# Compact copies of the normalised activations for the merge-gate products, placed over memory that is dead by then

A Trainium2 kernel in raw Bass, reviewed for correctness before it was run.

## The reference

~~~python
import math
import numpy as np
import jax
import jax.numpy as jnp
from jax import lax
D_MODEL = 2048
BATCH = 1
SEQ = 256
DEPTH = 1
N_META = 16
GRID_W = 64
C_HY = 1024
HY_ORDER = 2
HY_EMB = 33
HY_HID = 64
SHORT_K = 3
C_FN = 1024
FN_GROUPS = 4
C_NA = 1024
NA_HEADS = 16
NA_HEAD_DIM = C_NA // NA_HEADS
NA_KH_MAX = 8
NA_KW = 16
NA_QB = 16
NA_KU = 32
N_BRANCH = 3
EPS = 1e-6
NEG_INF = -1e30
SPLIT_SIZES = ((HY_ORDER + 1) * C_HY, C_HY, C_FN, C_FN, 3 * C_NA, C_NA, N_BRANCH * D_MODEL)
N_IN = sum(SPLIT_SIZES)
kernel_name = 'hybrid_hyena_fnet_natten_encoder'
def rmsnorm(x, g):
    xf = x.astype(jnp.float32)
    y = xf * lax.rsqrt(jnp.mean(xf * xf, axis=-1, keepdims=True) + EPS)
    return (y * g.astype(jnp.float32)).astype(x.dtype)
def short_conv(x, w, b):
    L = x.shape[1]
    p = SHORT_K // 2
    xp = jnp.pad(x, ((0, 0), (p, p), (0, 0)))
    y = xp[:, 0:L] * w[0]
    for j in range(1, SHORT_K):
        y = y + xp[:, j:j + L] * w[j]
    return y + b
def hyena_filters(L, w1, b1, w2, b2, w3, b3, w4, freq, decay):
    f32 = jnp.float32
    t = jnp.linspace(0.0, 1.0, L, dtype=f32)[:, None]
    bands = (HY_EMB - 1) // 2
    w = 2.0 * math.pi * jnp.arange(L, dtype=f32)[:, None] / L
    f = jnp.linspace(1e-4, bands - 1, bands, dtype=f32)[None, :]
    z = jnp.concatenate([t, jnp.cos(f * w), -jnp.sin(f * w)], axis=-1)
    fr = freq.astype(f32)
    h = jnp.sin(fr * (z @ w1.astype(f32) + b1.astype(f32)))
    h = jnp.sin(fr * (h @ w2.astype(f32) + b2.astype(f32)))
    h = jnp.sin(fr * (h @ w3.astype(f32) + b3.astype(f32)))
    h = (h @ w4.astype(f32)).reshape(L, HY_ORDER, 2, C_HY)
    h = h * jnp.exp(-t[:, :, None, None] * jnp.abs(decay.astype(f32)))
    hf = h[:, :, 0]
    hb = h[:, :, 1]
    k = jnp.concatenate([hf, jnp.zeros((1, HY_ORDER, C_HY), f32), hb[1:][::-1]], axis=0)
    return jnp.fft.rfft(k, axis=0)
def fftconv(v, kf, skip):
    L = v.shape[1]
    vf = jnp.fft.rfft(v.astype(jnp.float32), n=2 * L, axis=1)
    y = jnp.fft.irfft(vf * kf[None], n=2 * L, axis=1)[:, :L]
    return y + v.astype(jnp.float32) * skip.astype(jnp.float32)
def hyena_mixer(u, x1, x2, kf, skip):
    z = fftconv(u, kf[:, 0], skip[0])
    z = x1.astype(jnp.float32) * z
    z = fftconv(z, kf[:, 1], skip[1])
    z = x2.astype(jnp.float32) * z
    return z.astype(u.dtype)
def fourier_mixer(xb):
    B, L, C = xb.shape
    xg = xb.astype(jnp.float32).reshape(B, L, FN_GROUPS, C // FN_GROUPS)
    y = jnp.fft.fft2(xg, axes=(1, 3), norm='ortho').real
    return y.reshape(B, L, C).astype(xb.dtype)
def na_tables(rows):
    kh = min(NA_KH_MAX, rows)
    rs = np.clip(np.arange(rows) - kh // 2, 0, rows - kh)
    cs = np.clip(np.arange(GRID_W) - NA_KW // 2, 0, GRID_W - NA_KW)
    ncb = GRID_W // NA_QB
    cu = np.clip(np.arange(ncb) * NA_QB - NA_KW // 2, 0, GRID_W - NA_KU)
    col_idx = cu[:, None] + np.arange(NA_KU)[None, :]
    qcol = np.arange(ncb)[:, None] * NA_QB + np.arange(NA_QB)[None, :]
    kcol = col_idx[:, None, :]
    qcs = cs[qcol][:, :, None]
    mask = (kcol >= qcs) & (kcol < qcs + NA_KW)
    dc_idx = np.clip(kcol - qcol[:, :, None] + NA_KW - 1, 0, 2 * NA_KW - 2)
    return kh, rs, col_idx, mask, dc_idx
def neighborhood_attention(q, k, v, rpb, meta_bias):
    B, Lt, _ = q.shape
    n = Lt - N_META
    rows = n // GRID_W
    kh, rs, col_idx, mask, dc_idx = na_tables(rows)
    H, dh = NA_HEADS, NA_HEAD_DIM
    scale = dh ** -0.5
    f32 = jnp.float32
    def heads(t):
        return t.reshape(B, Lt, H, dh).transpose(0, 2, 1, 3)
    qh, kh_, vh = heads(q), heads(k), heads(v)
    q_m, k_m, v_m = qh[:, :, :N_META], kh_[:, :, :N_META], vh[:, :, :N_META]
    def grid(t):
        return t[:, :, N_META:].reshape(B, H, rows, GRID_W, dh)
    q_g, k_g, v_g = grid(qh), grid(kh_), grid(vh)
    mb = meta_bias.astype(f32)
    rpb32 = rpb.astype(f32)
    s_m = jnp.einsum('bhqd,bhmd->bhqm', q_m, k_m).astype(f32) * scale + mb[None, :, None, :]
    o_m = jnp.einsum('bhqm,bhmd->bhqd', jax.nn.softmax(s_m, axis=-1).astype(v.dtype), v_m)
    ncb = GRID_W // NA_QB
    def row(args):
        q_r, r, r0 = args
        kb = lax.dynamic_slice_in_dim(k_g, r0, kh, axis=2)[:, :, :, col_idx]
        vb = lax.dynamic_slice_in_dim(v_g, r0, kh, axis=2)[:, :, :, col_idx]
        qb = q_r.reshape(B, H, ncb, NA_QB, dh)
        s_g = jnp.einsum('bhnqd,bhrnkd->bhnqrk', qb, kb).astype(f32) * scale
        dr = r0 + jnp.arange(kh, dtype=jnp.int32) - r + (NA_KH_MAX - 1)
        bias = jnp.take(rpb32, dr, axis=1)[:, :, dc_idx]
        s_g = s_g + bias.transpose(0, 2, 3, 1, 4)[None]
        s_g = jnp.where(mask[:, :, None, :], s_g, NEG_INF)
        s_x = jnp.einsum('bhnqd,bhmd->bhnqm', qb, k_m).astype(f32) * scale + mb[None, :, None, None, :]
        s = jnp.concatenate([s_g.reshape(B, H, ncb, NA_QB, kh * NA_KU), s_x], axis=-1)
        p = jax.nn.softmax(s, axis=-1).astype(v.dtype)
        p_g = p[..., :kh * NA_KU].reshape(B, H, ncb, NA_QB, kh, NA_KU)
        p_x = p[..., kh * NA_KU:]
        o = jnp.einsum('bhnqrk,bhrnkd->bhnqd', p_g, vb) + jnp.einsum('bhnqm,bhmd->bhnqd', p_x, v_m)
        return o.reshape(B, H, GRID_W, dh)
    o_rows = lax.map(row, (jnp.moveaxis(q_g, 2, 0), jnp.arange(rows, dtype=jnp.int32),
                           jnp.asarray(rs, dtype=jnp.int32)))
    o_g = jnp.moveaxis(o_rows, 0, 2).reshape(B, H, n, dh)
    o = jnp.concatenate([o_m, o_g], axis=2)
    return o.transpose(0, 2, 1, 3).reshape(B, Lt, C_NA)
def mixer_layer(h, norm_g, w_in, conv_w, conv_b, w1, b1, w2, b2, w3, b3, w4, freq, decay, skip,
                rpb, meta_bias, w_a, w_b, w_c, w_out):
    L = h.shape[1]
    xn = rmsnorm(h, norm_g)
    z = xn @ w_in
    idx = [int(i) for i in np.cumsum(SPLIT_SIZES)[:-1]]
    hy_in, hy_gate, fn_in, fn_gate, qkv, na_gate, merge = jnp.split(z, idx, axis=-1)
    hy_in = short_conv(hy_in, conv_w, conv_b)
    u, x1, x2 = jnp.split(hy_in, HY_ORDER + 1, axis=-1)
    kf = hyena_filters(L, w1, b1, w2, b2, w3, b3, w4, freq, decay)
    y_a = hyena_mixer(u, x1, x2, kf, skip) * jax.nn.silu(hy_gate)
    y_b = fourier_mixer(fn_in) * jax.nn.silu(fn_gate)
    q, k, v = jnp.split(qkv, 3, axis=-1)
    y_c = neighborhood_attention(q, k, v, rpb, meta_bias) * jax.nn.silu(na_gate)
    g_a, g_b, g_c = jnp.split(jax.nn.sigmoid(merge), N_BRANCH, axis=-1)
    m = g_a * (y_a @ w_a) + g_b * (y_b @ w_b) + g_c * (y_c @ w_c)
    return h + m @ w_out
def setup_inputs(seed: int = 0) -> dict:
    key = jax.random.key(seed)
    ks = jax.random.split(key, 24)
    def nrm(k, shape, std):
        return std * jax.random.normal(k, shape, jnp.float32)
    L = SEQ + N_META
    decay0 = jnp.linspace(math.log(1e-2) / 1.5, math.log(1e-2) / 0.3, C_HY, dtype=jnp.float32)
    return {
        'x': nrm(ks[0], (BATCH, SEQ, D_MODEL), 1.0),
        'meta_tokens': nrm(ks[1], (N_META, D_MODEL), 1.0),
        'norm_g': 1.0 + nrm(ks[2], (DEPTH, D_MODEL), 0.02),
        'w_in': nrm(ks[3], (DEPTH, D_MODEL, N_IN), D_MODEL ** -0.5),
        'hy_conv_w': nrm(ks[4], (DEPTH, SHORT_K, (HY_ORDER + 1) * C_HY), SHORT_K ** -0.5),
        'hy_conv_b': nrm(ks[5], (DEPTH, (HY_ORDER + 1) * C_HY), 0.02),
        'hy_flt_w1': nrm(ks[6], (DEPTH, HY_EMB, HY_HID), HY_EMB ** -0.5),
        'hy_flt_b1': nrm(ks[7], (DEPTH, HY_HID), 0.1),
        'hy_flt_w2': nrm(ks[8], (DEPTH, HY_HID, HY_HID), HY_HID ** -0.5),
        'hy_flt_b2': nrm(ks[9], (DEPTH, HY_HID), 0.1),
        'hy_flt_w3': nrm(ks[10], (DEPTH, HY_HID, HY_HID), HY_HID ** -0.5),
        'hy_flt_b3': nrm(ks[11], (DEPTH, HY_HID), 0.1),
        'hy_flt_w4': nrm(ks[12], (DEPTH, HY_HID, HY_ORDER * 2 * C_HY), 0.5 * L ** -0.5),
        'hy_flt_freq': 1.0 + nrm(ks[13], (DEPTH, HY_HID), 0.1),
        'hy_decay': jnp.broadcast_to(decay0, (DEPTH, HY_ORDER, 2, C_HY)) + nrm(ks[14], (DEPTH, HY_ORDER, 2, C_HY), 0.1),
        'hy_skip': nrm(ks[15], (DEPTH, HY_ORDER, C_HY), 0.5),
        'na_rpb': nrm(ks[16], (DEPTH, NA_HEADS, 2 * NA_KH_MAX - 1, 2 * NA_KW - 1), 0.1),
        'na_meta_bias': nrm(ks[17], (DEPTH, NA_HEADS, N_META), 0.1),
        'w_branch_a': nrm(ks[18], (DEPTH, C_HY, D_MODEL), C_HY ** -0.5),
        'w_branch_b': nrm(ks[19], (DEPTH, C_FN, D_MODEL), C_FN ** -0.5),
        'w_branch_c': nrm(ks[20], (DEPTH, C_NA, D_MODEL), C_NA ** -0.5),
        'w_out': nrm(ks[21], (DEPTH, D_MODEL, D_MODEL), D_MODEL ** -0.5),
        'final_g': 1.0 + nrm(ks[22], (D_MODEL,), 0.02),
    }
def reference(x, meta_tokens, norm_g, w_in, hy_conv_w, hy_conv_b, hy_flt_w1, hy_flt_b1, hy_flt_w2,
              hy_flt_b2, hy_flt_w3, hy_flt_b3, hy_flt_w4, hy_flt_freq, hy_decay, hy_skip, na_rpb,
              na_meta_bias, w_branch_a, w_branch_b, w_branch_c, w_out, final_g):
    B = x.shape[0]
    meta = jnp.broadcast_to(meta_tokens[None].astype(x.dtype), (B, N_META, D_MODEL))
    h = jnp.concatenate([meta, x], axis=1)
    for i in range(DEPTH):
        h = mixer_layer(h, norm_g[i], w_in[i], hy_conv_w[i], hy_conv_b[i],
                        hy_flt_w1[i], hy_flt_b1[i], hy_flt_w2[i], hy_flt_b2[i], hy_flt_w3[i], hy_flt_b3[i],
                        hy_flt_w4[i], hy_flt_freq[i], hy_decay[i], hy_skip[i],
                        na_rpb[i], na_meta_bias[i], w_branch_a[i], w_branch_b[i], w_branch_c[i], w_out[i])
    return rmsnorm(h, final_g)[:, N_META:]
_drawn_inputs = setup_inputs
def setup_inputs(seed=0):
    import zlib
    import numpy as np
    out = dict(_drawn_inputs(seed))
    spreads = {}
    factors = {'norm_g': 4.802,
     'hy_conv_b': 3.776,
     'na_rpb': 50.936,
     'na_meta_bias': 173.157,
     'final_g': 22.656}
    for name, (base, spread) in spreads.items():
        noise = np.random.default_rng([zlib.crc32(name.encode()), seed]).standard_normal(out[name].shape)
        drawn = base * np.exp(spread * noise) if base else spread * noise
        out[name] = jnp.asarray(drawn.astype(out[name].dtype))
    for name, factor in factors.items():
        out[name] = (out[name] * factor).astype(out[name].dtype)
    return out
~~~

## The kernel before

This version passed the check below.

Parts that the change does not touch are left out, as marked.

~~~python
from contextlib import ExitStack
import math
import numpy as np
import concourse.bass as bass
from concourse import mybir
F32 = mybir.dt.float32
F32R = mybir.dt.float32r
ALU = mybir.AluOpType
ACT = mybir.ActivationFunctionType
D = 2048
L = 272
NM = 16
NG = L - NM
C = 1024
CC = 256
CH = C // CC
KT = D // 128
EPS = 1e-6
GRID_W = 64
KW = 16
HEADS = 16
HC = HEADS // CH
RPB_R, RPB_C = 15, 31
HID, EMB = 64, 33
FFT_N = 2 * L
HL = L // 2
TOK = [(NM, 128), (NM + 128, 128), (0, NM)]
BLOCKS = [("u", 0, L), ("q", 6 * C, NG), ("k", 7 * C, L), ("v", 8 * C, L), ("x1", C, L), ("x2", 2 * C, NG + 2),
          ("hgate", 3 * C, NG), ("fin", 4 * C, L), ("ngate", 9 * C, NG), ("fgate", 5 * C, NG)]
NBLK = len(BLOCKS)
S1 = 2 * NBLK
EARLY = 4
W2 = CH * S1
WB = 2 * CC
JW = D // WB
S2 = 18
W3 = W2 + JW * S2
NW = W3 + 4 * JW
FK = CC // 2 + 1
STACK = 64 + NM
BRANCHES = (1, 0, 2)
PLACE = (2, 0, 1)
NG_F = 2 * CH
TWO_PI = 2.0 * math.pi
MAGIC = 1.5 * 2.0 ** 23
BT = NM + 6 * GRID_W + NM
RPB_W = 5 * RPB_C + GRID_W
CLAMP = 3.1415925
BLOCK_AT = {name: i for i, (name, _, _) in enumerate(BLOCKS)}
LAST = CH - 1
# ... lines 51 to 56 left out
def blocks_read(c, name):
    before = 2 + c * NBLK + BLOCK_AT[name] + 1
    return before - 1 if c == LAST and name == "ngate" else before
def copies_made(c, name):
    return 1 + c * (NBLK - 2) + ("u", "q", "k", "x1", "x2", "hgate", "ngate", "fgate").index(name) + 1
FPOS = np.concatenate([np.arange(256, L), np.arange(0, 256, 2), np.arange(1, 256, 2)])
FSTACK = 4 * 128 + 8 * NM
FWIDE = FSTACK + 4 * 128 + 2 * NM
# ... lines 65 to 133 left out
def build(nc, x, meta, w_stream, filt_in, sym_in, fch_in, ftok_in, net_in, negt_in, mask_in, ident_in, params_in, w4,
          decay, rpb, mbias, final_g, out):
    y_dram = nc.dram_tensor("branch_y", [3, 128, 2 * CH, NG], F32, kind="Internal").ap()
# ... lines 137 to 150 left out
    w_lo = place("w_lo", [128, 4, 2, 4 * CC], F32R)
    xn_at = at[0]
    xn_hi = place("xn_hi", [128, KT, L], F32R)
    xn_lo = place("xn_lo", [128, KT, L], F32R)
    w_hi = place("w_hi", [128, 2, 2, 4 * CC], F32R)
    mix_at = at[0]
# ... lines 157 to 210 left out
    qk_at = at[0]
    q_two = place("q_two", [128, HC, NG], F32R)
    k_hi = place("k_hi", [128, HC, L + NM], F32R)
    k_lo = place("k_lo", [128, HC, L + NM], F32R)
    qk_end = at[0]
    at[0] = qk_at
    fi_hi = place("fi_hi", [128, 2, L], F32R)
    fi_lo = place("fi_lo", [128, 2, L], F32R)
    fi = place("fi", [128, 2, L])
    gate = place("gate", [128, 2, NG])
    at[0] += 128
    envel = place("envel", [128, 2, 2, CC])
    assert at[0] <= qk_end
    at[0] = qk_end
    u = place("u", [128, 2, L])
    prod = place("prod", [128, 3, 2, CC])
    at[0] = xin_at
    xin = place("xin", [128, 3, D])
    at[0] = attn_at
    net = place("net", [HID, 3 * HID + 4 + L])
    mlpw, zt = net[:, 0:3 * HID + 4], net[0:EMB, 3 * HID + 4:]
    red = place("red", [HID, 4, L])
    hid = place("hid", [HID, L])
    assert at[0] <= attn_end
    at[0] = mix_at
    m_hi = place("m_hi", [128, KT, NG], F32R)
    m_lo = place("m_lo", [128, KT, NG], F32R)
    m_end = at[0]
    at[0] = mix_at
    y_raw = place("y_raw", [128, 3, 2 * CH * NG])
    at[0] = m_end
    yb_hi = place("yb_hi", [128, 3, 2 * CH, NG], F32R)
    yb_lo = place("yb_lo", [128, 3, 2 * CH, NG], F32R)
    mgate = place("mgate", [128, 2, 2, WB])
    msum = place("msum", [128, 2, WB])
    mterm = place("mterm", [128, 2, WB])
    at[0] = xn_at
    h = place("h", [128, 2, D])
    fg = place("fg", [128, D])
    at[0] = m_end
    hg = place("hg", [128, 2, D])
    fsq = place("fsq", [128, 2, JW])
    fjunk = place("fjunk", [128, 2, D])
    CW, CB, SK, NGC = 0, 72, 96, 112
    with ExitStack() as ctx:
        ps = ctx.enter_context(nc.psum_tensor("ps", [128, 8, 512], F32))
        def sem(name):
            return ctx.enter_context(nc.semaphore(name))
        w_landed = [sem(f"w_landed{i}") for i in range(4)]
        hi_done = sem("hi_done")
        lo_done = sem("lo_done")
        half_used = sem("half_used")
        out_mm = sem("out_mm")
        mt_mm = sem("mt_mm")
        x_landed = [sem(f"x_landed{i}") for i in range(3)]
        first_landed = sem("first_landed")
        meta_scaled = sem("meta_scaled")
        ident_landed = sem("ident_landed")
        small_landed = sem("small_landed")
        table_landed = {n: sem(f"{n}_landed") for n in ("filt", "sym", "fch", "ftok")}
        mask_landed = sem("mask_landed")
        w4_landed = sem("w4_landed")
        dec_landed = sem("dec_landed")
        hid_hi = sem("hid_hi")
        hid_done = sem("hid_done")
        w4hi_done = sem("w4hi_done")
        w4lo_done = sem("w4lo_done")
        mlp_mm = sem("mlp_mm")
        mlp_red = sem("mlp_red")
        mlp_sin = sem("mlp_sin")
        x_sq = sem("x_sq")
        eps_set = sem("eps_set")
        x_std = sem("x_std")
# ... lines 284 to 311 left out
        y_full = sem("y_full")
        yhi_done = sem("yhi_done")
        ylo_done = sem("ylo_done")
        inv_mm = sem("inv_mm")
        fold_done = sem("fold_done")
        unfolded = sem("unfolded")
        s_mm = sem("s_mm")
        smax_done = sem("smax_done")
        exp_done = sem("exp_done")
        p_done = sem("p_done")
        pt_mm = sem("pt_mm")
        pt_hi = sem("pt_hi")
        pt_lo = sem("pt_lo")
        pv_mm = sem("pv_mm")
        o_half = sem("o_half")
        o_done = sem("o_done")
        fi_done = sem("fi_done")
        fihi_done = sem("fihi_done")
        n1_mm = sem("n1_mm")
        n1_hi = sem("n1_hi")
        n1_lo = sem("n1_lo")
        n2_mm = sem("n2_mm")
        ya_done = sem("ya_done")
        yb_done = sem("yb_done")
        yc_done = sem("yc_done")
        y_written = sem("y_written")
        b_landed = sem("b_landed")
        b_ready = sem("b_ready")
        y_landed = [sem(f"y_landed{i}") for i in range(3)]
        bhi_done = sem("bhi_done")
        blo_done = sem("blo_done")
        gate_done = sem("gate_done")
        br_read = sem("br_read")
        msum_done = sem("msum_done")
        mhi_done = sem("mhi_done")
        mlo_done = sem("mlo_done")
        h_landed = sem("h_landed")
        h_sum = sem("h_sum")
        hg_done = sem("hg_done")
        f_sq = sem("f_sq")
        f_var = sem("f_var")
        f_std = sem("f_std")
        f_rstd = sem("f_rstd")
        f_done = sem("f_done")
        f1_done = sem("f1_done")
        out_written = sem("out_written")
        pool_link = sem("pool_link")
        zeroed = sem("zeroed")
        dve_link = sem("dve_link")
        block = ctx.enter_context(nc.Block())
        SMALL = 10
        @block.sync
        def _(sp):
            sp.dma_start(net[:, :], net_in).then_inc(first_landed, 16)
            sp.dma_start(xin[0:NM, 2, :], meta).then_inc(x_landed[2], 16)
            sp.dma_start(xin[:, 0, :], x[0:128, :]).then_inc(x_landed[0], 16)
            sp.dma_start(xin[:, 1, :], x[128:256, :]).then_inc(x_landed[1], 16)
            sp.dma_start(ident[:, :], ident_in).then_inc(ident_landed, 16)
            sp.wait_ge(x_landed[1], 16)
            for w in range(4):
                sp.dma_start(raw[:, w, :], w_stream[w]).then_inc(w_landed[w], 16)
            for w in range(4, NW):
                sp.wait_ge(half_used, 2 * (w - 3))
                sp.dma_start(raw[:, w % 4, :], w_stream[w]).then_inc(w_landed[w % 4], 16)
            sp.wait_ge(f_done, 1)
            sp.dma_start(out[0:128, :], hg[:, 0, :]).then_inc(out_written, 16)
            sp.wait_ge(f_done, 2)
            sp.dma_start(out[128:256, 0:D // 2], hg[:, 1, 0:D // 2]).then_inc(out_written, 16)
            sp.wait_ge(out_written, 48)
        @block.gpsimd
        def _(pool):
            pool.dma_start(params[:, :], params_in).then_inc(small_landed, 16)
            pool.dma_start(negt[:, :], negt_in).then_inc(small_landed, 16)
# ... lines 385 to 429 left out
            load_bias_rows(0)
            pool.wait_ge(xt_mm, KT)
            nc.gpsimd.memset(y_hi[0:STACK, 2, :, :].rearrange("p r n -> p (r n)").bitcast(F32), 0.0).then_inc(zeroed, 1)
            load_filter(1)
# ... lines 434 to 436 left out
            def load_y(b, written):
                pool.wait_ge(y_written, written)
                pool.dma_start(y_raw[:, PLACE[b], :], y_dram[BRANCHES[b]].rearrange("p k n -> p (k n)")).then_inc(y_landed[b], 16)
            for c in range(LAST):
                pool.wait_ge(b_ready, c + 1)
                load_bias_rows(c + 1)
# ... lines 443 to 448 left out
                make_bias(c + 1)
            pool.wait_ge(n2_mm, CH)
            pool.wait_ge(h4_mm, 3 * NG_F)
            load_y(0, 16 * (3 * CH - 2))
            store_y(LAST, 0, ya_done)
            pool.wait_ge(inv_mm, 2 * CH)
            load_y(1, 16 * (3 * CH - 1))
            store_y(LAST, 2, yc_done)
            load_y(2, 16 * 3 * CH)
            pool.wait_ge(half_used, 2 * W3)
            for tt in range(2):
                pool.dma_start(h[:, tt, :], x[128 * tt:128 * tt + 128, :]).then_inc(h_landed, 16)
# ... lines 461 to 467 left out
        PAIR, FORMER = pair_of()
        @block.tensor
        def _(pe):
# ... lines 471 to 495 left out
            def make_h4(g, tt):
                p, n = TOK[tt]
                bank = 6 + (tt == 1)
                if tt == 0:
                    pe.wait_ge(w4lo_done, g + 1)
                    if g:
                        pe.wait_ge(k_done, g)
                if tt == 1 and g:
                    pe.wait_ge(kf_evac, g)
                    if g % 2 == 0:
# ... lines 506 to 541 left out
            def proj_slab(w, bank, half, p0):
                for nt in range(2):
                    pe.wait_ge(lo_done, 2 * w + nt + 1)
                    for k in range(8):
                        cols = slice(128 * k, 128 * k + 128)
                        last = three(ps[:, bank + nt, 0:L - p0], w_hi[:, w % 2, nt, cols], w_lo[:, w % 4, nt, cols],
                                     xn_hi[:, 8 * half + k, p0:L], xn_lo[:, 8 * half + k, p0:L], half == 0 and k == 0,
                                     half == 1 and k == 7)
                    last.then_inc(half_used, 1)
            def first_slab():
                for nt in range(2):
                    pe.wait_ge(lo_done, nt + 1)
                    for k in range(8):
                        if nt == 0:
                            pe.wait_ge(xt_lo, k + 1)
                        elif k == 4:
                            turn_x(range(12, KT))
                        cols = slice(128 * k, 128 * k + 128)
                        last = three(ps[:, nt, 0:L], w_hi[:, 0, nt, cols], w_lo[:, 0, nt, cols], xn_hi[:, k, :], xn_lo[:, k, :],
                                     k == 0, False)
                    last.then_inc(half_used, 1)
                    if nt == 0:
                        turn_x(range(8, 12))
# ... lines 565 to 580 left out
            def inverse():
                for i in range(2):
                    for ri in range(2):
# ... lines 584 to 589 left out
                        last = stacked(out_ap, y_hi[0:STACK, 2, ri, 128 * i:128 * i + 128], sym_hi[0:STACK, back:back + HL],
                                       False, True)
                last.then_inc(inv_mm, 1)
            def scores(hh):
                for a in range(2):
# ... lines 595 to 597 left out
                    last = mm(ps[:, 6 + a, 0:L], q_both, k_lo[:, hh, ks], start=False, stop=True)
                last.then_inc(s_mm, 1)
            def turn_p():
                for a in range(2):
# ... lines 602 to 623 left out
            def fnet_tokens():
# ... lines 625 to 632 left out
                last.then_inc(n2_mm, 1)
            def wide_slab(w, pair, a_hi, a_lo, k0, count, p0):
                for kh in range(2):
                    pe.wait_ge(lo_done, 2 * w + kh + 1)
                    for tt in range(2):
                        toks = slice(p0 + 128 * tt, p0 + 128 * tt + 128)
                        for kk in range(2):
                            k = k0 + 2 * kh + kk
                            cols = slice(WB * kk, WB * kk + WB)
                            last = three(ps[:, pair + tt, :], a_hi[:, k, toks], a_lo[:, k, toks], w_hi[:, w % 2, kh, cols],
                                         w_lo[:, w % 4, kh, cols], k == 0, k == count - 1)
                        if tt == 0 and w >= W3 and k == count - 1:
                            last.then_inc(out_mm, 1)
                    last.then_inc(half_used, 1)
            mlp_matmul(0)
            mlp_matmul(1)
# ... lines 649 to 655 left out
            first_slab()
            pe.wait_ge(xt_lo, KT)
            pe.wait_ge(hid_done, 1)
            make_h4(0, 0)
# ... lines 660 to 669 left out
            filter_xy(0)
            for c in range(CH):
                for t in range(S1):
                    name, _, n = BLOCKS[t // 2]
                    if t % 2 == 0:
                        pe.wait_ge(proj_read, 1 + c * NBLK + t // 2 - (c == LAST and name == "fgate"))
                    if c == LAST and name in ("fin", "fgate"):
                        q = t - 14 if name == "fin" else t - 16
                        wide_slab(slab_of(c, t), PAIR["gate", 0, 0], xn_hi, xn_lo, 4 * q, KT, NM)
                    else:
                        proj_slab(slab_of(c, t), 2 * (t // 2 % 2), t % 2, L - n)
# ... lines 681 to 750 left out
                    if t == 15:
# ... lines 752 to 754 left out
                        attend(3)
                    if c < LAST:
                        if t == 16:
                            pe.wait_ge(proj_read, blocks_read(c, "fin"))
# ... lines 759 to 768 left out
                            make_h4(2 * c + 2, 0)
                            make_h4(2 * c + 2, 1)
                        if t == 17:
                            make_h4(2 * c + 2, 2)
                        if t == 19:
                            filter_xy(2 * c + 2)
            def pair_free(kind):
                former = FORMER.get(kind)
                if former is None:
                    if kind == ("branch", 0, 0):
                        pe.wait_ge(unfolded, 2 * CH)
                    elif kind == ("gate", 0, 1):
                        pe.wait_ge(o_done, CH * HC)
                    else:
                        pe.wait_ge(proj_read, NBLK * CH)
                elif former[0] == "gate":
                    pe.wait_ge(gate_done, 3 * former[1] + former[2] + 1)
                elif former[0] == "branch":
                    pe.wait_ge(br_read, 3 * former[1] + former[2] + 1)
                elif former[0] == "turn":
                    pe.wait_ge(mlo_done, former[1] + 1)
                else:
                    pe.wait_ge(h_sum, 2 * former[1] + 2)
                return PAIR[kind]
            def turn_merged(j):
                pair = pair_free(("turn", j))
                pe.wait_ge(msum_done, j + 1)
                for k in range(4):
                    for tt in range(2):
                        last = nc.tensor.transpose(ps[:, pair + k // 2, NG * (k % 2) + 128 * tt:NG * (k % 2) + 128 * tt + 128],
                                                   msum[:, tt, 128 * k:128 * k + 128], ident[:, :])
                last.then_inc(mt_mm, 1)
            w = W2 + 4
            for j in range(JW):
                for b in range(3):
                    pair = PAIR["gate", j, b] if j == b == 0 else pair_free(("gate", j, b))
                    for q in range(4 if j or b else 0):
                        wide_slab(w, pair, xn_hi, xn_lo, 4 * q, KT, NM)
                        w += 1
                        if b == 0 and j and q == 1:
                            turn_merged(j - 1)
                    pair = pair_free(("branch", j, b))
                    pe.wait_ge(blo_done, b + 1)
                    for q in range(2):
                        wide_slab(w, pair, yb_hi[:, b, :, :], yb_lo[:, b, :, :], 4 * q, 8, 0)
                        w += 1
            def last_slabs(pair):
                for tt in range(2):
                    toks = slice(128 * tt, 128 * tt + 128)
                    for q in (2, 3):
                        for kh in range(2):
                            if tt == 0:
                                pe.wait_ge(mlo_done, q + 1)
                                pe.wait_ge(lo_done, 2 * (NW - 4 + q) + kh + 1)
                            for kk in range(2):
                                k = 4 * q + 2 * kh + kk
                                cols = slice(WB * kk, WB * kk + WB)
                                last = three(ps[:, pair + tt, :], m_hi[:, k, toks], m_lo[:, k, toks],
                                             w_hi[:, q % 2, kh, cols], w_lo[:, q, kh, cols], False, k == KT - 1)
                    last.then_inc(out_mm, 1)
            for i in range(JW):
                pair = pair_free(("out", i))
                for q in range(4 if i < JW - 1 else 2):
                    pe.wait_ge(mlo_done, q + 1)
                    wide_slab(w, pair, m_hi, m_lo, 4 * q, KT, 0)
                    w += 1
                    if i == 0 and q == 1:
                        turn_merged(JW - 1)
            last_slabs(pair)
        @block.scalar
        def _(act):
            A = nc.scalar.activation
            def split(w, part):
                act.wait_ge(w_landed[w % 4], (w // 4 + 1) * 16)
                if w > 1:
                    act.wait_ge(half_used, 2 * (w - 2) + part + 1)
                A(w_hi[:, w % 2, part, :], raw[:, w % 4, 1024 * part:1024 * part + 1024], ACT.Copy).then_inc(hi_done, 1)
            def split_both(w):
# ... lines 847 to 862 left out
            def turned_high(ks):
                for k in ks:
                    act.wait_ge(xt_mm, k + 1)
                    A(xn_hi[:, k, :], ps[:, 4 + k % 4, 0:L], ACT.Copy, scale=params[:, NGC + k:NGC + k + 1]).then_inc(xt_hi, 1)
            act.wait_ge(eps_set, 1)
            A(stat[:, 15:16], stat[:, 11:12], ACT.Sin)
# ... lines 869 to 919 left out
            A(hid_s[0:HID, :], hid[:, :], ACT.Copy).then_inc(hid_hi, 1)
            turned_high(range(12, KT))
            split(1, 1)
            act.wait_ge(zeroed, 1)
            def filter_step(c, t, place_):
                at_ = (t, place_)
                if c >= 0:
# ... lines 927 to 943 left out
                    if at_ == (4, 2):
                        keep_x(a)
                if c + 1 < CH:
                    b = 2 * c + 2
                    if at_ == (15, 1):
# ... lines 949 to 959 left out
            def evac(c, name, b):
                bank = bank_of(c, b)
                act.wait_ge(half_used, halves_of(c, b))
                src = ps[:, bank:bank + 2, 0:L]
                src16 = ps[:, bank:bank + 2, 0:NG]
# ... lines 965 to 989 left out
                else:
# ... lines 991 to 993 left out
                    if name == "hgate":
                        act.wait_ge(s_mm, c * HC + HC)
                    ins = A(gate[:, :, :], src16, ACT.Tanh, scale=0.5)
                ins.then_inc(a_ev, 1)
# ... lines 998 to 1007 left out
            def attended(c, hh):
# ... lines 1009 to 1011 left out
                if hh < HC - 1:
                    act.wait_ge(pt_mm, c * HC + hh + 2)
                if c and hh < 2:
                    act.wait_ge(yc_done, c)
                A(o[r, hh // 2, :].rearrange("p (r n) -> p r n", r=4),
# ... lines 1017 to 1033 left out
            def gated(j, b):
                m = 3 * j + b
                act.wait_ge(half_used, 2 * (W2 + S2 * j + 6 * b + 4))
                if m == 1:
                    act.wait_ge(y_written, 48 * CH)
                if m >= 2:
                    act.wait_ge(br_read, m - 1)
                pair = PAIR["gate", j, b]
                A(mgate[:, m % 2, :, :], ps[:, pair:pair + 2, :], ACT.Sigmoid).then_inc(gate_done, 1)
            def channels_high(f, second):
                if not second:
# ... lines 1045 to 1053 left out
            for p in range(EARLY):
# ... lines 1055 to 1061 left out
                if p == 3:
                    act.wait_ge(zeroed, 5)
                    channels_high(0, False)
                    evac(-1, "fgate", 9)
            for c in range(0, CH):
                for t in range(S1):
                    filter_step(c, t, 0)
# ... lines 1069 to 1072 left out
                    if t in (3, 11):
                        turned(c * 3 + (1 if t == 3 else 3), t_hi, uT_hi[:, 0:2, :], uT_hi[:, 2, :], 4, t_mm)
                    if t % 2 and BLOCKS[t // 2][0] != "v" and (c < LAST or t not in (15, 19)):
                        evac(c, BLOCKS[t // 2][0], t // 2)
                    if t == 4:
# ... lines 1078 to 1094 left out
                    if t == 13:
                        spectra(c, (2,), 1)
                    if t == 0 and c == 0:
                        channels_high(0, True)
                    if t in (16, 17) and c < LAST:
                        channels_high(c + 1, t == 17)
                    if c == LAST and t == 18:
                        split_branch(0)
                    if c == LAST and t == 19:
                        gated(0, 0)
            def merged_high(j):
                act.wait_ge(mt_mm, j + 1)
                pair = PAIR["turn", j]
                A(m_hi[:, 4 * j:4 * j + 4, :].rearrange("p k n -> p (k n)"),
                  ps[:, pair:pair + 2, :].rearrange("p a n -> p (a n)"), ACT.Copy).then_inc(mhi_done, 1)
            for j in range(JW):
                for t in range(0 if j else 4, S2):
                    if j == 0 and t in (5, 7):
                        split_branch((t - 3) // 2)
                    split_both(W2 + S2 * j + t + 2)
                    if j and t == 2:
                        merged_high(j - 1)
                    if t % 6 == 3:
# ... lines 1118 to 1123 left out
            for i in range(JW):
                for t in range(4):
                    if i == 0 and t == 1:
                        merged_high(JW - 1)
                    if W3 + 4 * i + t + 2 < NW:
# ... lines 1129 to 1141 left out
        def _(dve):
            V = nc.vector
# ... lines 1144 to 1176 left out
            def turned_low(ks):
                for k in ks:
                    dve.wait_ge(xt_hi, k + 1)
                    V.scalar_tensor_tensor(xn_lo[:, k, :], ps[:, 4 + k % 4, 0:L], params[:, NGC + k:NGC + k + 1],
                                           xn_hi[:, k, :].bitcast(F32), ALU.mult, ALU.subtract).then_inc(xt_lo, 1)
            def weights4_low(g):
                dve.wait_ge(w4hi_done, g + 1)
# ... lines 1184 to 1206 left out
            lo_part(hid_s[HID:2 * HID, :], hid[:, :], hid_s[0:HID, :]).then_inc(hid_done, 1)
            turned_low(range(12, KT))
            def sum_and_difference(g, tt):
                n, m = TOK[tt][1], 3 * g + tt
# ... lines 1211 to 1242 left out
            def filter_step(c, t, place_):
                at_ = (t, place_)
                if c >= 0:
# ... lines 1246 to 1263 left out
                    if at_ == (5, 1):
                        both_bins(a)
                if c + 1 < CH:
                    b = 2 * c + 2
                    if at_ == (15, 2):
# ... lines 1269 to 1280 left out
            def fold_fin(c, src, b):
                dve.wait_ge(half_used, halves_of(c, b))
                mirror = src[:, :, ::-1]
                V.tensor_copy(fi[:, :, NM + 128:L], mirror[:, :, 0:128])
# ... lines 1285 to 1290 left out
            def evac(c, name, b):
# ... lines 1292 to 1294 left out
                if name == "v":
                    dve.wait_ge(half_used, halves_of(c, b))
                    V.tensor_copy(v[:, :, :], src).then_inc(proj_read, 1)
                    return
# ... lines 1299 to 1375 left out
            def biased(c, hh):
                if hh == 0:
                    dve.wait_ge(b_ready, c + 1)
                dve.wait_ge(s_mm, c * HC + hh + 1)
                V.memset(stat[:, 11:12], 0.0)
                for a in range(2):
# ... lines 1382 to 1422 left out
            for p in range(EARLY):
# ... lines 1424 to 1430 left out
                if p == 3:
                    dve.wait_ge(zeroed, 5)
                    channels_low(0, False)
                    evac(-1, "fgate", 9)
            for c in range(0, CH):
                for t in range(S1):
                    filter_step(c, t, 0)
# ... lines 1438 to 1450 left out
                    if t in (3, 11):
                        turned(c * 3 + (1 if t == 3 else 3), t_hi, t_lo, uT_lo[:, :, :], uT_hi[:, 0:2, :], uT_hi[:, 2, :], 4)
                    if t % 2 and (c < LAST or t not in (15, 19)):
                        evac(c, BLOCKS[t // 2][0], t // 2)
                    if t == 0 and c == 0:
                        channels_low(0, True)
                    if t == 1 and c == 0:
                        fourier_gated(0, 2)
                    if t == 4:
                        spectra(c, (0, 1), 0)
                    if t == 5:
                        sum_f(2 * c + 1)
                    if t == 6:
                        spectra(c, (2,), 0)
                    if t in (8, 10, 12, 14):
                        turned(c * HC + (t - 6) // 2, pt_hi, pt_lo, pT_lo[:, :, :], pT_hi[:, :, :], pT_rest, 6, NG, 32)
                    if t in (10, 12, 14):
                        attended(c, (t - 10) // 2)
                    if t == 8:
                        turned_values(c)
                    if t == 9:
                        dve.wait_ge(inv_mm, c * 2 + 1)
                        unfold(c, u, SK, 0)
                        link(V.tensor_tensor(x1[:, :, :], x1[:, :, :], u[:, :, :], ALU.mult))
                        dve.wait_ge(t_mm, c * 3 + 1)
                        fold(x1)
                    if t == 12:
                        spectra(c, (0, 1), 1)
                    if t == 13:
                        spectra(c, (2,), 1)
                    if t == 15:
                        dve.wait_ge(inv_mm, c * 2 + 2)
                        unfold(c, x1, SK + 8, NM)
                        attended(c, 3)
                        link(V.tensor_tensor(u[:, :, NM:L], u[:, :, NM:L], x2[:, :, NM:L], ALU.mult))
                        dve.wait_ge(y_written, c * 48 + 16)
                        V.scalar_tensor_tensor(ystage[:, :, :], u[:, :, NM:L], 0.5, gate[:, :, :], ALU.mult, ALU.mult).then_inc(ya_done, 1)
                    if t in (16, 17) and c < LAST:
                        channels_low(c + 1, t == 17)
                    if t == 17:
                        dve.wait_ge(y_written, c * 48 + 32)
                        dve.wait_ge(proj_read, blocks_read(c, "ngate"))
                        V.scalar_tensor_tensor(ystage[:, :, :], o[:, :, :], 0.5, gate[:, :, :], ALU.mult, ALU.mult).then_inc(yc_done, 1)
                    if t == 19 and c < LAST:
                        fourier_gated(c + 1, blocks_read(c, "fgate"))
                    if t == 18 and c == LAST:
                        split_branch(0)
            def merged_low(j):
                dve.wait_ge(mhi_done, j + 1)
                pair = PAIR["turn", j]
                lo_part(m_lo[:, 4 * j:4 * j + 4, :].rearrange("p k n -> p (k n)"),
                        ps[:, pair:pair + 2, :].rearrange("p a n -> p (a n)"),
                        m_hi[:, 4 * j:4 * j + 4, :].rearrange("p k n -> p (k n)")).then_inc(mlo_done, 1)
            def weighted(j, b):
                m = 3 * j + b
                dve.wait_ge(half_used, 2 * (W2 + S2 * j + 6 * b + 6))
                dve.wait_ge(gate_done, m + 1)
                pair = PAIR["branch", j, b]
                if b == 0:
                    if j:
                        dve.wait_ge(mt_mm, j)
                    else:
                        dve.wait_ge(y_written, 48 * CH)
                    V.tensor_tensor(msum[:, :, :], mgate[:, m % 2, :, :], ps[:, pair:pair + 2, :], ALU.mult).then_inc(br_read, 1)
                else:
                    V.tensor_tensor(mterm[:, :, :], mgate[:, m % 2, :, :], ps[:, pair:pair + 2, :], ALU.mult).then_inc(br_read, 1)
                    dve.wait_ge(br_read, m + 1)
                    ins = V.tensor_tensor(msum[:, :, :], msum[:, :, :], mterm[:, :, :], ALU.add)
                    if b == 1:
                        link(ins)
                    else:
                        ins.then_inc(msum_done, 1)
            for j in range(JW):
                for t in range(0 if j else 4, S2):
                    if j == 0 and t in (5, 7):
                        split_branch((t - 3) // 2)
                    split_both(W2 + S2 * j + t + 2)
                    if j and t == 2:
                        merged_low(j - 1)
                    if t % 6 == 5:
                        weighted(j, t // 6)
            def add_block(i, tt):
                cols = slice(WB * i, WB * i + WB)
                if i == 0 and tt == 0:
                    dve.wait_ge(h_landed, 48)
                if tt == 0 or i == JW - 1:
                    dve.wait_ge(out_mm, i + tt + 1)
                else:
                    dve.wait_ge(half_used, 2 * (W3 + 4 * i + 4))
                V.tensor_tensor(h[:, tt, cols], h[:, tt, cols], ps[:, PAIR["out", i] + tt, :], ALU.add).then_inc(h_sum, 1)
                dve.wait_ge(h_sum, 2 * i + tt + 1)
                V.tensor_tensor(hg[:, tt, cols], h[:, tt, cols], fg[:, cols], ALU.mult).then_inc(hg_done, 1)
            for i in range(JW):
                for t in range(4):
                    if t == 3:
                        add_block(i, 0)
                    if i == 0 and t == 1:
                        merged_low(JW - 1)
                    if W3 + 4 * i + t + 2 < NW:
                        split_both(W3 + 4 * i + t + 2)
                if i < JW - 1:
                    add_block(i, 1)
            def reciprocal_deviation(tt):
                dve.wait_ge(f_sq, 2 * JW - 1 + tt)
                link(V.tensor_reduce(stat[:, tt:tt + 1], fsq[:, tt, :], mybir.AxisListType.X, ALU.add))
                V.tensor_scalar(stat[:, 4 + tt:5 + tt], stat[:, tt:tt + 1], 1.0 / D, EPS, ALU.mult, ALU.add).then_inc(f_var, 1)
                dve.wait_ge(f_std, tt + 1)
                V.reciprocal(stat[:, 6 + tt:7 + tt], stat[:, 8 + tt:9 + tt]).then_inc(f_rstd, 1)
                dve.wait_ge(f_rstd, tt + 1)
            reciprocal_deviation(0)
            dve.wait_ge(hg_done, 2 * JW - 1)
            V.tensor_scalar(hg[:, 0, :], hg[:, 0, :], stat[:, 6:7], None, ALU.mult).then_inc(f_done, 1)
            add_block(JW - 1, 1)
            reciprocal_deviation(1)
            dve.wait_ge(hg_done, 2 * JW)
            V.tensor_scalar(hg[:, 1, 0:D // 2], hg[:, 1, 0:D // 2], stat[:, 7:8], None, ALU.mult).then_inc(f_done, 1)
def slab_stream(w_in, wa, wb, wc, wo):
    def slab(w, k0, c0):
        return w[k0:k0 + 1024, c0:c0 + CC].reshape(8, 128, 2, 128).transpose(1, 2, 0, 3).reshape(128, 8 * CC)
    turned = np.concatenate([np.arange(128), np.arange(CC - 1, 127, -1)])
    by_chunk = (np.arange(CH)[:, None] * CC + turned[None, :]).reshape(-1)
    wb = wb[by_chunk]
    w_in = w_in.copy()
# ... lines 1574 to 1585 left out
    slabs = block("fin", 0) + block("fgate", 0)
    for c in range(CH):
        for name, _, _ in BLOCKS:
            if name in ("fin", "fgate"):
                slabs += block(name, c + 1) if c < LAST else (merge[0:2] if name == "fin" else merge[2:4])
            else:
                slabs += block(name, c)
# ... lines 1593 to 1598 left out
def kernel(x, meta_tokens, norm_g, w_in, hy_conv_w, hy_conv_b, hy_flt_w1, hy_flt_b1, hy_flt_w2, hy_flt_b2, hy_flt_w3,
# ... lines 1600 to 1607 left out
    arrays = {
# ... lines 1609 to 1619 left out
        "params_in": np.concatenate([by_tile(hy_conv_w, 24), by_tile(hy_conv_b, 24), by_tile(hy_skip, 8),
                                     by_tile(norm_g, 16)], axis=1),
        "w4": host(hy_flt_w4)[0].reshape(HID, 2, 2, CH, CC).transpose(3, 1, 0, 2, 4).reshape(NG_F, HID, 2 * CC),
        "decay": host(hy_decay)[0].reshape(2, 2, CH, CC).transpose(2, 0, 1, 3).reshape(NG_F, 2 * CC),
        "rpb": host(na_rpb)[0].reshape(-1),
        "mbias": host(na_meta_bias)[0].reshape(CH, HC * NM),
        "final_g": host(final_g),
    }
    arrays = {n: np.ascontiguousarray(a) for n, a in arrays.items()}
    nc = bacc.Bacc("TRN2", target_bir_lowering=False, num_devices=1)
    args = {n: nc.dram_tensor(n, a.shape, mybir.dt.from_np(a.dtype), kind="ExternalInput").ap() for n, a in arrays.items()}
    out = nc.dram_tensor("out", [NG, D], F32, kind="ExternalOutput").ap()
# ... lines 1632 to 1635 left out
~~~

## The change

The merge-gate products use only the 256 grid tokens of the normalised input. VectorE therefore copies those columns of `xn_hi` and `xn_lo` into dense `[128, KT, NG]` tensors near the end of the last chunk. `xg_hi` lies after `mterm`, over buffers of the mixer phase that are finished, and `xg_lo` lies over `xn_hi` once TensorE has read it for the last time. From the second gate block on, `wide_slab` reads `xg_hi` and `xg_lo` with token offset 0, gated by a new semaphore `xg_done`.

~~~diff
--- before.py
+++ after.py
@@ -243,8 +243,11 @@
     yb_lo = place("yb_lo", [128, 3, 2 * CH, NG], F32R)
     mgate = place("mgate", [128, 2, 2, WB])
     msum = place("msum", [128, 2, WB])
     mterm = place("mterm", [128, 2, WB])
+    xg_hi = place("xg_hi", [128, KT, NG], F32R)
+    at[0] = xn_at
+    xg_lo = place("xg_lo", [128, KT, NG], F32R)
     at[0] = xn_at
     h = place("h", [128, 2, D])
     fg = place("fg", [128, D])
     at[0] = m_end
@@ -344,8 +347,9 @@
         br_read = sem("br_read")
         msum_done = sem("msum_done")
         mhi_done = sem("mhi_done")
         mlo_done = sem("mlo_done")
+        xg_done = sem("xg_done")
         h_landed = sem("h_landed")
         h_sum = sem("h_sum")
         hg_done = sem("hg_done")
         f_sq = sem("f_sq")
@@ -801,10 +805,12 @@
             w = W2 + 4
             for j in range(JW):
                 for b in range(3):
                     pair = PAIR["gate", j, b] if j == b == 0 else pair_free(("gate", j, b))
+                    if j == 0 and b == 1:
+                        pe.wait_ge(xg_done, 2)
                     for q in range(4 if j or b else 0):
-                        wide_slab(w, pair, xn_hi, xn_lo, 4 * q, KT, NM)
+                        wide_slab(w, pair, xg_hi, xg_lo, 4 * q, KT, 0)
                         w += 1
                         if b == 0 and j and q == 1:
                             turn_merged(j - 1)
                     pair = pair_free(("branch", j, b))
@@ -1494,8 +1500,12 @@
                     if t == 19 and c < LAST:
                         fourier_gated(c + 1, blocks_read(c, "fgate"))
                     if t == 18 and c == LAST:
                         split_branch(0)
+                    if t == 19 and c == LAST:
+                        dve.wait_ge(inv_mm, 2 * CH)
+                        dve.wait_ge(s_mm, HC * CH)
+                        V.tensor_copy(xg_hi[:, :, :], xn_hi[:, :, NM:L].bitcast(F32)).then_inc(xg_done, 1)
             def merged_low(j):
                 dve.wait_ge(mhi_done, j + 1)
                 pair = PAIR["turn", j]
                 lo_part(m_lo[:, 4 * j:4 * j + 4, :].rearrange("p k n -> p (k n)"),
@@ -1524,8 +1534,12 @@
                 for t in range(0 if j else 4, S2):
                     if j == 0 and t in (5, 7):
                         split_branch((t - 3) // 2)
                     split_both(W2 + S2 * j + t + 2)
+                    if j == 0 and t == 4:
+                        dve.wait_ge(half_used, 2 * (W2 + 4))
+                        dve.wait_ge(xg_done, 1)
+                        V.tensor_copy(xg_lo[:, :, :], xn_lo[:, :, NM:L].bitcast(F32)).then_inc(xg_done, 1)
                     if j and t == 2:
                         merged_low(j - 1)
                     if t % 6 == 5:
                         weighted(j, t // 6)
~~~

## The check

The check is the build for the chip, then a run in the instruction-level simulator with its race detector on. The run must end, and the outputs must be finite and agree with the reference within bounds. The ways it can end:

A. it passes
B. a data race: two accesses to the same memory (SBUF, PSUM or DRAM) that nothing orders, a PSUM bank conflict among them
C. a semaphore race: a wait that different increments can meet, or an increment or clear that is not ordered with a wait and can change what the wait sees
D. deadlock or hang: instructions wait on each other for ever, whether the build finds the cycle, the simulator stops, or the run times out
E. NaN or inf turns up in an output or on the way
F. wrong values: finite, but they differ from the reference by more than the check allows
G. a read of memory that was never written or still holds another tile's data, or an access out of bounds
H. the build refuses the kernel: no space, an operand or instruction that the hardware rules do not allow, or a check of the builder such as low-precision accumulation
I. the chip stops the program with an error

## The review, before the run

**`xg_lo` over `xn_hi`.** This is the boldest reuse. `xg_lo` takes 16·256 = 4096 words from `xn_at`. `xn_hi` takes 16·272 = 4352, so the destination lies wholly inside `xn_hi` and never touches its source `xn_lo`.
- The last TensorE read of `xn_hi` is slab 4+60+19 = 83 = W2+3. Every slab up to that one adds two to `half_used`, so `dve.wait_ge(half_used, 2 * (W2 + 4))` waits for exactly 168.
- The other late reader is the `xg_hi` copy, closed by `dve.wait_ge(xg_done, 1)`.
- The early writes by ScalarE and VectorE are ordered through `xt_hi`, `xt_lo` and TensorE's later use.

**First use.** Gate (0,0) still runs on `xn_*` in the last chunk's `fin` and `fgate` slots, and its later loop is `range(0)`. The first slab on `xg_*` is 86 (j=0, b=1), behind `pe.wait_ge(xg_done, 2)`. Both increments come from VectorE, and the second follows a wait on the first, so no count is ambiguous.

**Deadlock.** At j=0, t=4 VectorE splits slab 86, then makes the second copy.
- Splitting 86 on ScalarE needs `half_used` up to 170, which is slab 84.
- Slab 84 needs `blo_done` 1 (VectorE, t=18) and its low parts, which are split two slots ahead.
- Slab 85 is split at t=19, before the new copy.
- TensorE blocks only after slab 85, so there is no cycle. The `range(4, S2)` loop does reach t=4.

**`xg_hi` placement.** This deserves the least trust, because much of the layout is not shown. It covers mix_at+24576 to +28672.
- It lies above `hg`, `fsq` and `fjunk`, which end at m_end+8208, and above `mterm`. None of the merge-phase buffers in view lands on it.
- The new `inv_mm` and `s_mm` waits point at inverse operands and the q/k area. Both counts were already reached earlier on VectorE: `inv_mm` 8 at t=15, `s_mm` 16 in `biased(LAST, 3)`.
- `gate` shares the q/k area. Its last reader is the `yc` product on VectorE itself at t=17, and that product waits on `proj_read`.
- TensorE's last attention product precedes `attended(c, 3)` at t=15. After that TensorE only runs slabs.
- The remaining asynchronous reader is the store of `ystage` for `yc`, and no `y_written` wait stands before the new copy. The old code makes the first `msum` write and the `mgate` write at m=1 wait for `y_written` 48·CH. That places the 512-word `ystage` around `msum`, which ends 1024 words below `xg_hi`. This is an inference.

**Space.** `raw` must share memory with `w_lo`: both are rings of four, and the reload of a slab waits on `half_used`. Then mix_at is about 8192+8704+4096 words plus small permanents, near 21.3k. `xg_hi` ends near 50k words, under the roughly 53k words (208 KiB) that the Trainium skill's SBUF page calls usable on trn2.

**Later overwrites.** `h` is loaded over `xg_lo` after `half_used` reaches 2·W3, past every gate slab. `fg` starts at word 4096 from `xn_at`, just beyond `xg_lo`. Its load is not shown, but it already had to respect the old `xn_lo` reads.

**Indices and numerics.** Tokens `NM:L` become 0:256. `wide_slab` with p0=0 slices 0:128 and 128:256, the same tokens as before. The copies read fp32 views of values already rounded to float32r and write float32r, so they should be exact. Both tensors are fully written, so no NaN can come from unwritten memory. Same-size `bitcast(F32)` views are already used elsewhere.

**VectorE fast mode.** Source and destination are disjoint in both copies, so the two-port split of the stream cannot damage data.

Chances: A 79%, B 9%, C 1%, D 2%, E 1%, F 3%, G 1%, H 4%, I 0%.

Forecast: A

## The result

The version failed with a data race.

~~~text
RaceCondition: Single-core race (core 0)
WRITE(xg_hi_119) without proper synchronization with prior op READ(gate_103) which is DVE instruction #930, but this WRITE is only synchronized with DVE instructions through #929.
Prior Instruction I-11835 : DVE TensorScalarPtr wait:S[proj_read]>=40 out=[dt.float32@ystage_92_set:[[512, 128], [1, 512]]] in=[dt.float32@o_91_set:[[512, 128], [1, 512]], 0.5, dt.float32@gate_103_set:[[512, 128], [1, 512]]] op0=AluOpType.mult reverse0=False op1=AluOpType.mult reverse1=False apply_transpose=False is_tensor_scalar_addr=False is_scalar_tensor_tensor=True is_tensor_tensor_scan=False negate_second_output=False  update:S[yc_done]++1
Current Instruction I-11848 : DVE TensorCopy wait:S[s_mm]>=16 out=[dt.float32r@xg_hi_119_set:[[4096, 128], [1, 4096]]] in=[dt.float32@xn_hi_56_set+16:[[4352, 128], [272, 16], [1, 256]]]  update:S[xg_done]++1
~~~

## The repair

A later version passed the same check. Against the failing version:

~~~diff
--- before.py
+++ after.py
@@ -1497,18 +1497,19 @@
                         dve.wait_ge(y_written, c * 48 + 32)
                         dve.wait_ge(proj_read, blocks_read(c, "ngate"))
                         V.scalar_tensor_tensor(ystage[:, :, :], o[:, :, :], 0.5, gate[:, :, :], ALU.mult, ALU.mult).then_inc(yc_done, 1)
                     if t == 19 and c < LAST:
                         fourier_gated(c + 1, blocks_read(c, "fgate"))
                     if t == 18 and c == LAST:
                         split_branch(0)
                     if t == 19 and c == LAST:
                         dve.wait_ge(inv_mm, 2 * CH)
+                        dve.wait_ge(yc_done, CH)
                         dve.wait_ge(s_mm, HC * CH)
                         V.tensor_copy(xg_hi[:, :, :], xn_hi[:, :, NM:L].bitcast(F32)).then_inc(xg_done, 1)
             def merged_low(j):
                 dve.wait_ge(mhi_done, j + 1)
                 pair = PAIR["turn", j]
                 lo_part(m_lo[:, 4 * j:4 * j + 4, :].rearrange("p k n -> p (k n)"),
                         ps[:, pair:pair + 2, :].rearrange("p a n -> p (a n)"),
                         m_hi[:, 4 * j:4 * j + 4, :].rearrange("p k n -> p (k n)")).then_inc(mlo_done, 1)
             def weighted(j, b):
~~~

## Why

**The fault.** `xg_hi` shares SBUF bytes with `gate`, a buffer of the last mixer chunk. The last reader of `gate` is the product that VectorE issues at t == 17 of the last chunk:

`V.scalar_tensor_tensor(ystage[:, :, :], o[:, :, :], 0.5, gate[:, :, :], ALU.mult, ALU.mult).then_inc(yc_done, 1)`

Two trips later VectorE issues the new copy, `V.tensor_copy(xg_hi[:, :, :], xn_hi[:, :, NM:L].bitcast(F32)).then_inc(xg_done, 1)`. It overwrites those bytes. Only two waits precede it there:

- `dve.wait_ge(inv_mm, 2 * CH)`
- `dve.wait_ge(s_mm, HC * CH)`

Both semaphores count TensorE work. VectorE had already waited for both counts before the product: `inv_mm` 8 at t == 15, and `s_mm` 16 in `biased`. So neither wait can say that the later product has finished. Nothing else in front of the copy says it either.

**The message, matched to the code.** The prior instruction waits for `proj_read` at 40. For the last chunk `blocks_read(c, "ngate")` is 2 + 3·10 + 8 + 1 − 1 = 40, and the instruction updates `yc_done`. It is therefore the t == 17 product at c == LAST. The current instruction waits for `s_mm` at 16, which is `HC * CH` = 4·4, and updates `xg_done`. It reads `xn_hi` from offset 16 and writes 4096 words per partition, so it is the new copy.

The product is VectorE instruction #930. The copy is ordered only after VectorE instructions up to #929. The checker does not accept issue order between these two VectorE instructions as completion, so it reports a write after an unordered read.

**The repair.** It is one line, `dve.wait_ge(yc_done, CH)`, placed before the copy. The product increments `yc_done` once in each of the four chunks, so the value 4 is reached only when the last chunk's product has completed. VectorE then holds the copy until the read of `gate` is over.

This is a real ordering on completion, so it cures the race rather than silencing the check. It cannot deadlock: the product stands earlier in VectorE's own queue. The line's place between the other two waits does not matter, because all three come before the copy.

The diff contains nothing else and that version passed. The placement of `xg_hi`, the placement of `xg_lo`, the slab counts and the second copy therefore passed the check as written. That second copy already had its own wait of this kind, `dve.wait_ge(xg_done, 1)`, because it overwrites what the first copy reads.

**Not settled.** `qk_at` is computed in lines that are left out, so the exact offset of `gate` inside `xg_hi` cannot be worked out here; the message shows only that they overlap. Which chain of semaphores carries the ordering as far as #929 is not shown. Whether the two original waits are needed at all was not run.

## On a chip

Nothing shown proves harm on a chip: the unordered pair is a VectorE read followed by a VectorE write, with `split_branch(0)` at t == 18 called between them. The VectorE page of the Trainium skill reports stale data for consecutive instructions where the second reads what the first wrote, and says that one intervening VectorE instruction removes it; it measures no case of a write after a read. The certain objection is the checker's, and the wait is what guarantees the order.

## The review in hindsight

The review found the exact pair and let it go: "`gate` shares the q/k area. Its last reader is the `yc` product on VectorE itself at t=17, and that product waits on `proj_read`." It assumed that two instructions of one engine are ordered by issue alone. The `proj_read` wait stands in front of the product, so it can order only earlier work before the product and says nothing about when the product ends. Calling the `ystage` store "the remaining asynchronous reader" repeats the assumption.

The code showed otherwise in several places. VectorE waits on its own increments in `dve.wait_ge(br_read, m + 1)` and `dve.wait_ge(h_sum, 2 * i + tt + 1)`. In the change itself, `dve.wait_ge(xg_done, 1)` orders the second copy behind the first copy's read. The review accepted that wait as what closes the hazard on `xn_hi`, but did not ask for its counterpart on `gate`.

It had also noted that both counts at the new copy "were already reached earlier on VectorE". That should have told it that the two waits add nothing later than t == 15, while the read of `gate` comes at t == 17.

The suspicion about `ystage` was not the failing pair, and the repaired version passed without a `y_written` wait there.

## What to carry to other kernels

When a new buffer is laid over old ones, list the last accesses to every old buffer, on each engine and by DMA, and name for each the semaphore by which the new writer learns that it has completed. Do this for accesses on the writer's own engine too: in hand-synchronised code the race detector does not take program order between compute instructions of one engine other than TensorE as completion. A wait whose count was already reached before the hazardous instruction was issued cannot show that this instruction has completed.
